# A change to a kernel

A Trainium2 kernel in raw Bass. Each change is traced through the code before it is run; then its result is given, and at the end why.

## The inputs

From the reference program:

~~~python
D_MODEL = 1024
BATCH = 1
SEQ = 1024
DEPTH = 1
CHUNK = 64
D_MIX = D_MODEL
D_MLSTM = D_MIX // 2
D_POOL = D_MIX - D_MLSTM
N_MLSTM_HEADS = 4
HEAD_DIM = D_MLSTM // N_MLSTM_HEADS
POOL_WINDOWS = (2, 4, 8, 16)
N_POOL_GROUPS = len(POOL_WINDOWS)
POOL_GROUP_DIM = D_POOL // N_POOL_GROUPS
CONV_WIDTH = 4
D_FF = 4 * D_MODEL
OFF_Q = 0
OFF_K = OFF_Q + D_MLSTM
OFF_V = OFF_K + D_MLSTM
OFF_G = OFF_V + D_MLSTM
OFF_O = OFF_G + 2 * N_MLSTM_HEADS
OFF_P = OFF_O + D_MLSTM
D_IN = OFF_P + D_POOL
ALPHA = (2.0 * DEPTH) ** 0.25
BETA = (8.0 * DEPTH) ** -0.25
LN_EPS = 1e-5
_first_inputs = first_inputs
_narrow_inputs = first_inputs
N_META = 16
Q_BLOCK = 128
D_CONV = 512
CONV_WIDTH_2 = 31
N_HEADS = 8
QK_NOPE = 64
QK_ROPE = 32
V_HEAD = 64
D_ATTN = N_HEADS * V_HEAD
Q_LORA = 384
KV_LORA = 256
ROPE_THETA = 10000.0
D_MIX_2 = D_CONV + D_ATTN
D_IN_2 = 2 * D_CONV + Q_LORA + KV_LORA + QK_ROPE
D_FF_2 = 2816
FFN_CONV_WIDTH = 3
EPS = 1e-6
NEG = -1e30
D_MIX_3 = 2 * D_MODEL
def setup_inputs(seed=0):
    out = dict(first_inputs(seed))
    for name, value in second_inputs(seed + 1).items():
        if name != "x":
            out[name + "_2"] = value
    for name, value in third_inputs(seed + 2).items():
        if name != "x":
            out[name + "_3"] = value
    return out
def setup_inputs(seed=0):
    import zlib
    import numpy as np
    out = dict(_drawn_inputs(seed))
    spreads = {}
    factors = {}
    for name, (base, spread) in spreads.items():
        noise = np.random.default_rng([zlib.crc32(name.encode()), seed]).standard_normal(out[name].shape)
        drawn = base * np.exp(spread * noise) if base else spread * noise
        out[name] = __import__('jax').numpy.asarray(drawn.astype(out[name].dtype))
    for name, factor in factors.items():
        out[name] = (out[name] * factor).astype(out[name].dtype)
    return out
~~~

## The kernel

This version passes the check below. Parts that the changes do not touch are left out, as marked.

~~~python
from contextlib import ExitStack
import numpy as np
import concourse.bass as bass
from concourse import mybir
P = 128
S = 1024
D = 1024
DC = D // P
META = 16
WIDE = 1044
F32, F32R = mybir.dt.float32, mybir.dt.float32r
ACT, ALU, AX = mybir.ActivationFunctionType, mybir.AluOpType, mybir.AxisListType
ALPHA = 2.0 ** 0.25
LN_EPS, EPS = 1e-5, 1e-6
BLOCKS = 8
TWO = [(0, 512), (512, 512)]
THREE = [(0, 348), (348, 348), (696, 348)]
FFN2 = [(14, 342), (356, 342), (698, 342)]
H1, FF1 = 4, 32
OFF_G, OFF_O, OFF_P = 1536, 1544, 2056
CONV1 = 4
H2, QK, NOPE, ROPE = 8, 96, 64, 32
CONV2, FF2, CONV3 = 31, 22, 3
H3, CHUNK = 4, 64
OFF3 = dict(u=0, v=1024, gate=2048, q=3072, k=3584, bv=4096, bgate=5120, lr=6144)
N_BLOCKS = (
# ... lines 27 to 30 left out
N_TILES = -(-N_BLOCKS // BLOCKS)
VECTORS = [
# ... lines 33 to 38 left out
VCOL = {}
for _name, _n in VECTORS:
    VCOL[_name] = sum(n for _, n in VECTORS[:len(VCOL)])
N_VEC = sum(n for _, n in VECTORS)
class Engine:
    def __init__(self, sem):
        self.sem, self.count, self.steps, self.waited = sem, 0, [], {}
    def wait(self, after):
        for token in after:
            if token is None:
                continue
            if isinstance(token, list):
                self.wait(token)
                continue
            sem, value = token
            if self.waited.get(sem.name, 0) < value:
                self.waited[sem.name] = value
                self.steps.append(lambda e, sem=sem, value=value: e.wait_ge(sem, value))
    def run(self, step, after=()):
        self.wait(after)
        self.steps.append(step)
    def do(self, step, after=()):
        self.wait(after)
        self.count += 1
        self.steps.append(lambda e: step(e).then_inc(self.sem, 1))
        return (self.sem, self.count)
    def last(self):
        return (self.sem, self.count) if self.count else None
    def emit(self, e):
        for step in self.steps:
            step(e)
class Dma:
    def __init__(self, engine, sem):
        self.engine, self.sem, self.count = engine, sem, 0
    def start(self, out, in_, after=()):
        self.count += 16
        self.engine.run(lambda e: e.dma_start(out() if callable(out) else out,
                                              in_() if callable(in_) else in_).then_inc(self.sem, 16), after)
        return (self.sem, self.count)
class Program:
    def __init__(self, nc, ctx, dram):
# ... lines 80 to 99 left out
        self.ps = ctx.enter_context(nc.psum_tensor("psum", [P, 8, 512], F32))
# ... lines 101 to 111 left out
    def sem(self, name):
        return self.ctx.enter_context(self.nc.semaphore(name))
    def sbuf(self, name, shape, dt=F32, ctx=None):
        return (ctx or self.ctx).enter_context(self.nc.sbuf_tensor(name, shape, dt))
    def everything(self):
        return [e.last() for e in (self.pe, self.dve, self.act, self.pool)]
    def column(self, name, i):
        c = VCOL[name] + i
        return self.vec[:, c:c + 1]
    def activation(self, out, in_, func, after, bias=0.0, scale=1.0, accum=None):
        if accum is None:
            return self.act.do(lambda e: e.activation(out, in_, func, bias=bias, scale=scale), after)
        return self.act.do(lambda e: e.activation(out, in_, func, bias=bias, scale=scale, accum_out=accum), after)
    def copy(self, out, in_, after):
        return self.act.do(lambda e: e.copy(out, in_), after)
    def tt(self, out, a, b, op, after, eng=None):
        return (eng or self.dve).do(lambda e: e.tensor_tensor(out, a, b, op), after)
    def ts(self, out, a, s1, s2, op0, op1, after):
        if s2 is None:
            return self.dve.do(lambda e: e.tensor_scalar(out, a, s1, None, op0), after)
        return self.dve.do(lambda e: e.tensor_scalar(out, a, s1, s2, op0, op1), after)
    def stt(self, out, a, s, b, op0, op1, after):
        return self.dve.do(lambda e: e.scalar_tensor_tensor(out, a, s, b, op0, op1), after)
    def dcopy(self, out, in_, after):
        return self.dve.do(lambda e: e.tensor_copy(out, in_), after)
    def memset(self, out, value, after=()):
        return self.dve.do(lambda e: e.memset(out, value), after)
    def mm(self, products, after, transpose=False):
        def step(e):
            for out, lhsT, rhs, start, stop in products:
                if transpose:
                    ins = e.transpose(out, lhsT, rhs)
                else:
                    ins = e.matmul(out, lhsT, rhs, start=start, stop=stop, skip_group_check=True)
            return ins
        return self.pe.do(step, after)
# ... lines 148 to 161 left out
    def load_tile(self, n):
        if n < len(self.w_landed):
            return
        freed = self.w_ready[n - 3] if n >= 3 else None
        self.w_landed.append(self.w_dma[n % 3].start(self.w_raw[n % 3][:, :, :], self.dram["w"][n], [freed]))
# ... lines 167 to 169 left out
        banks = range(first, first + width)
# ... lines 171 to 174 left out
        token = None
# ... lines 176 to 181 left out
                def step(e, whi=self.w_hi[tile % 3][:, at, :], wlo=self.w_lo[tile % 3][:, at, :],
                         out=self.ps[:, first + i, 0:m], xhi=hi(k)[:, t0:t0 + m], xlo=lo(k)[:, t0:t0 + m],
                         first_k=k == 0, last_k=last_k):
                    e.matmul(out, whi, xhi, start=first_k, stop=False, skip_group_check=True)
                    e.matmul(out, whi, xlo, start=False, stop=False, skip_group_check=True)
                    return e.matmul(out, wlo, xhi, start=False, stop=last_k, skip_group_check=True)
# ... lines 188 to 203 left out
    def product(self, *args):
        self.jobs.append(self.product_steps(*args))
    def pump(self, n):
        while n > 0 and self.jobs:
            try:
                next(self.jobs[0])
                n -= 1
            except StopIteration:
                self.jobs.pop(0)
    def drain(self, keep=0):
        while len(self.jobs) > keep:
            for _ in self.jobs.pop(0):
                pass
    def take_slot(self):
        first = 3 * self.slot
        self.slot = (self.slot + 1) % 2
        return [first, first + 1, first + 2]
    def free(self, banks, token):
        for b in banks:
            self.bank_free[b] = token
    def x_parts(self):
        return (lambda k: self.x_hi[:, k, :]), (lambda k: self.x_lo[:, k, :])
    def split(self, src, k, t0, t1, after, hi=None, lo=None, eng=None):
        hi, lo = self.x_hi if hi is None else hi, self.x_lo if lo is None else lo
        high = self.copy(hi[:, k, t0:t1], src, after)
        return self.tt(lo[:, k, t0:t1], src, hi[:, k, t0:t1].bitcast(F32), ALU.subtract, [high, after], eng)
    def split_scaled(self, src, column, k, t0, t1, after, grid=lambda t: t):
        hi, lo = grid(self.x_hi[:, k, t0:t1]), grid(self.x_lo[:, k, t0:t1])
        high = self.activation(hi, src, ACT.Copy, after, scale=column)
        return self.stt(lo, src, column, hi.bitcast(F32), ALU.mult, ALU.subtract, [high, after])
    def ones_product(self, view, pieces, banks, after):
        return self.mm([(self.ps[:, b, 0:m], self.ones[:, :], view[:, t0:t0 + m], True, True)
                        for b, (t0, m) in zip(banks, pieces)], [after, self.const, [self.bank_free[b] for b in banks]])
    def inverse_root(self, out, scratch, sums, n, eps, after, factor=None):
        eps_col = self.tiny[:, 0:1] if eps == LN_EPS else self.tiny[:, 1:2]
        a = self.activation(out, sums, ACT.Ln, [after, self.const], bias=eps_col, scale=1.0 / n)
        b = self.activation(out, out, ACT.Exp, [a], scale=-0.5)
        c = self.tt(scratch, out, out, ALU.mult, [b])
        d = self.stt(scratch, sums, n * eps, scratch, ALU.add, ALU.mult, [c])
        e = self.ts(scratch, scratch, -0.5 / n, 1.5, ALU.mult, ALU.add, [d])
        return self.tt(out, out, scratch, ALU.mult, [e])
    def norm(self, xs, ready, pieces, n, eps, scratch, squares, banks=(0, 1, 2), center=False, after=None, fill=0):
        view = lambda t: t[:, pieces[0][0]:pieces[-1][0] + pieces[-1][1]]
        grid = lambda t: view(t).rearrange("p (a b) -> p a b", a=len(pieces))
        banks = list(banks)[:len(pieces)]
        sums = self.ps[:, banks[0]:banks[0] + len(pieces), 0:pieces[0][1]]
        rstd, mean, tmp = scratch
        if center:
            x, r = xs[0], ready[0]
            if len(xs) > 1:
                x = tmp
                r = self.tt(view(tmp), view(xs[0]), view(xs[1]), ALU.add, [ready[0], ready[1], after])
                for y, s in zip(xs[2:], ready[2:]):
                    r = self.tt(view(tmp), view(tmp), view(y), ALU.add, [r, s])
            s = self.ones_product(x, pieces, banks, r)
            self.pump(fill)
            m = self.activation(grid(mean), sums, ACT.Copy, [s, self.dve.last(), after], scale=1.0 / n)
            self.free(banks, m)
            ready = [self.tt(view(x), view(x), view(mean), ALU.subtract, [m, r, s]) for x, r in zip(xs, ready)]
        sums_of = Moments(self, squares[0], squares[1:] + (tmp,) if isinstance(squares, tuple) else list(squares[1:]) + [tmp],
                          len(xs), view, [after, self.dve.last()])
        for x, r in zip(xs, ready):
            sums_of.square(view(x), r)
        s = self.ones_product(squares[0], pieces, banks, sums_of.token)
        self.pump(fill)
        rs = self.inverse_root(grid(rstd), grid(tmp), sums, n, eps, [s, self.dve.last(), after])
        self.free(banks, rs)
        return rs, ready
def layer_norm(p, xs, ready, sums_token, mean, rstd, tmp, squares, n, eps, apply, after, fill=0):
    used = [after] * len(squares)
    centred, roots, turn = {}, [], 0
# ... lines 275 to 290 left out
        root = p.inverse_root(rstd[:, cols], tmp[:, cols], p.ps[:, 6 + i, :], n, eps, [roots[i], after])
# ... lines 292 to 296 left out
class Moments:
    def __init__(self, p, total, squares, n, view=lambda t: t, after=None):
        self.p, self.total, self.squares, self.view, self.token, self.i = p, total, squares, view, None, 0
        self.used, self.after = [after] * len(squares), after
    def square(self, x, ready, scale=1.0):
        p, i = self.p, self.i
        self.i += 1
        if i == 0:
            self.token = p.activation(self.view(self.total), x, ACT.Square, [ready, self.after], scale=scale)
            return
        r = i % len(self.squares)
        sq = self.view(self.squares[r])
        c = p.activation(sq, x, ACT.Square, [ready, self.used[r]], scale=scale)
        self.token = self.used[r] = p.tt(self.view(self.total), self.view(self.total), sq, ALU.add, [c, self.token])
def block_of(name, k, cols):
    return (name, k * P, P, [(0, cols, P)] if isinstance(cols, int) else cols)
FILL = (20, 2, 8)
def layer_1(p):
    nc, dram, ps = p.nc, p.dram, p.ps
# ... lines 316 to 334 left out
    T = [p.res[:, i, :] for i in range(8)] + [work[:, i, :] for i in range(7)]
# ... lines 336 to 343 left out
    def take_gates(view, banks, tok):
        return p.ts(gts[0:36, :], ps[0:36, banks[0]:banks[0] + 2, :], gate_bias[0:36, :], None, ALU.add, None, [tok, const])
# ... lines 346 to 356 left out
    A, B, M, AM = work[0:4, 3, 0:S], row_b[0:4, 0:S], row_m[0:4, 0:S], row_am[0:4, 0:S]
# ... lines 358 to 370 left out
            def take(view, banks, tok, n=n):
                if n == "o":
                    e = p.activation(o_sig[h % 2][:, 0:S], view, ACT.Sigmoid, [tok, state["o"][h % 2]])
                elif n == "v":
                    e = p.copy(v_f[:, 0:S], view, [tok, state["v_f"], res_free])
                else:
                    e = p.copy((q_in if n == "q" else k_in)[:, 3:3 + S], view, [tok, state["q_in"], res_free])
                out[n] = e
                return e
# ... lines 380 to 405 left out
        for row, dst, tok in ((M, m_bc, mt), (AM, floor, amt)):
# ... lines 407 to 423 left out
            def scores(i):
                j, t0, w = blocks[i]
                bank = 4 + i % 2
                return p.mm([(ps[:, bank, 0:w], k_t[:, j * P:(j + 1) * P], q_t[:, t0:t0 + w], True, True)],
                            [ready, p.bank_free[bank]])
            def weights(i, n):
                j, t0, w = blocks[i]
                pr = prob[:, (n % 2) * 512:(n % 2) * 512 + w]
                c = p.ts(pr, m_bc[:, t0:t0 + w], b_cols[:, j, h:h + 1], 0.0, ALU.subtract, ALU.max, [m_tok, cols, state["prob"][n % 2]])
                return pr, p.activation(pr, pr, ACT.Exp, [c], scale=-1.0)
# ... lines 434 to 500 left out
        banks = [4 + 2 * (g % 2), 5 + 2 * (g % 2)]
        t = p.mm([(ps[:, banks[i], :], w_pool[:, g, :], mix[:, 4 + g, i * 512:(i + 1) * 512], True, True) for i in range(2)],
                 [pooled[g], const, p.bank_free[banks[0]], p.bank_free[banks[1]]])
        view, scale = ps[:, banks[0]:banks[0] + 2, :], p.column("pool_scale", g)
        grid = lambda t: t.rearrange("p (a b) -> p a b", a=2)
# ... lines 506 to 509 left out
    free = p.everything()
# ... lines 511 to 518 left out
        def take(view, banks, tok, m=m):
            c = p.stt(real(m), real(m), ALPHA, view, ALU.mult, ALU.add, [tok, x_back[m // 2]])
            r_ready.append(c)
            if m == 1:
                p.tt(total, real(0), real(1), ALU.add, [r_ready, free])
            elif m > 1:
                p.tt(total, total, real(m), ALU.add, [c, (p.dve.sem, p.dve.count - 1)])
            return c
# ... lines 527 to 532 left out
    def apply(k, i, cols, x, r, after):
        c = p.stt(x, x, p.column("ln1_g", k), r, ALU.mult, ALU.mult, after)
        c = p.activation(x, x, ACT.Identity, [c], bias=p.column("ln1_b", k))
        x1[k][i] = p.split(x, k, cols.start, cols.stop, [c, old])
# ... lines 537 to 548 left out
    def hidden(j):
        def take(view, banks, tok):
            r = tmp[:, j % 2, :]
            e = p.activation(r, view, ACT.Relu, [tok, t_used[j % 2]])
            c = p.tt(r, r, r, ALU.mult, [e])
            c = p.split(r, j % 6, 0, S, [c, h_used[j % 6]], h_hi, h_lo)
            h_ready[j] = t_used[j % 2] = c
            return e
        p.product([block_of("w_ff1", k, j * P) for k in range(8)], hi, lo, TWO, x1, take)
        p.drain()
    def project(g):
        ks = range(4 * g, 4 * g + 4)
        for m in range(8):
            def take(view, banks, tok, m=m):
                out = real(m)
                c = p.stt(out, out, ALPHA if g == 0 else 1.0, view, ALU.mult, ALU.add, [tok, acc[m], x1[m]])
                acc[m] = c
                if g == FF1 // 4 - 1 and m:
                    p.tt(total[:, :], real(0) if m == 1 else total[:, :], real(m), ALU.add, [c, acc[0], (p.dve.sem, p.dve.count - 1), switch])
                return c
# ... lines 569 to 577 left out
                hidden(4 * g + j)
        if g + 1 < FF1 // 4:
            hidden(4 * g + 4)
            hidden(4 * g + 5)
        project(g)
    summed = p.ones_product(total[:, :], TWO, [4, 5], p.dve.last())
    switch = p.everything()
    ctx.close()
    return acc, summed, switch
FILL2 = (12, 6, 1, 1)
LAG = 2
def layer_2(p, acc, summed, switch):
    nc, dram, ps = p.nc, p.dram, p.ps
    hi, lo = p.x_parts()
    real = lambda k: p.res[:, k, META:META + S]
    grid = lambda t: t.rearrange("p (a b) -> p a b", a=3)
    ctx = ExitStack()
    mix = p.sbuf("mix_2", [P, 8, WIDE], ctx=ctx)
    u_pad = p.sbuf("u_padded", [P, 4, CONV2 - 1 + WIDE], ctx=ctx)
    work = p.sbuf("work_2", [P, 4, WIDE], ctx=ctx)
    small = p.sbuf("v_and_probs_of_meta", [P, 3, P], ctx=ctx)
    col = p.sbuf("softmax_columns", [P, 4, 4], ctx=ctx)
    pair_out = p.sbuf("pair_out", [P, 2, P], ctx=ctx)
    M = [mix[:, i, :] for i in range(8)]
    meta_dma = Dma(p.sp, p.sem("meta_landed"))
    meta = meta_dma.start(p.res[:, :, 0:META], dram["meta"], switch)
    pad = [p.memset(p.res[:, :, META + S:WIDE], 0.0, switch)]
    pad += [p.memset(x[:, :, META + S:WIDE].bitcast(F32), 0.0, switch) for x in (p.x_hi, p.x_lo)]
    edges = [p.split_scaled(p.res[:, k, 0:META], p.column("mix_norm_g_2", k), k, 0, META, [meta, switch]) for k in range(8)]
    mean, rstd, tmp, total, part = M[0], M[1], M[2], M[3], M[4]
    meta_sq = part[:, 0:8 * META].rearrange("p (k t) -> p k t", k=8)
    c = p.activation(meta_sq, p.res[:, :, 0:META], ACT.Square, [meta, switch])
    e = p.dve.do(lambda e: e.tensor_reduce(total[:, 0:META], part[:, 0:8 * META].rearrange("p (k t) -> p t k", k=8), AX.X, ALU.add), [c])
    total_ends = [e, p.memset(total[:, META + S:WIDE], 0.0, switch)]
    h_ready, x_ready = [PerPiece([None] * 2) for _ in range(8)], [PerPiece([None] * 3) for _ in range(8)]
# ... lines 613 to 615 left out
    def apply(k, i, cols, x, r, after):
        c = p.stt(x, x, p.column("ln2_g", k), r, ALU.mult, ALU.mult, after)
        c = h_ready[k][i] = p.activation(x, x, ACT.Identity, [c], bias=p.column("ln2_b", k))
        s = p.split_scaled(x, p.column("mix_norm_g_2", k), k, META + cols.start, META + cols.stop, [c, switch])
        if i == 0:
            x_ready[k][0] = [s, edges[k]]
# ... lines 622 to 632 left out
    free = [spilled, x_ready]
    T = [p.res[:, i, :] for i in range(8)] + [work[:, i, :] for i in range(4)]
    rope_t, sig, rms = T[6], T[7], T[8]
    rope_dma = Dma(p.sp, p.sem("rope_landed"))
    rope = rope_dma.start(rope_t, dram["rope"], free)
    zeros = p.memset(u_pad[:, :, 0:CONV2 - 1], 0.0, switch)
    def rms_of(total, ready, n, out, scratch, after):
        banks = p.take_slot()
        t = p.ones_product(total, THREE, banks, ready)
        r = p.inverse_root(grid(out), grid(scratch), ps[:, banks[0]:banks[0] + 3, 0:348], n, EPS, [t, after])
        p.free(banks, r)
        return r
    mix_rms = []
    def need_rms():
        if not mix_rms:
            mix_rms.append(rms_of(total, totals, D, rms, tmp, [x_ready, p.dve.last()]))
    def leave(out, rows=slice(0, P)):
        def take(view, banks, tok):
            need_rms()
            return p.tt(grid(out)[rows], ps[rows, banks[0]:banks[0] + 3, 0:348], grid(rms)[rows], ALU.mult, [tok, mix_rms, free])
        return take
    def w_in(cols, take):
        p.product([block_of("w_in_2", k, cols) for k in range(8)], hi, lo, THREE, x_ready, take)
        p.drain()
        return p.dve.last()
    def compressed(first, n, total):
        m = Moments(p, total, [T[10]], n, after=p.dve.last())
        for i in range(first, first + n):
            m.square(T[i], w_in(1024 + i * P, leave(T[i])))
            fill(FILL2[1])
        return m
    def normed(m, first, n, name):
        r = rms_of(T[9], m.token, n * P, T[11], T[10], p.dve.last())
        return [p.stt(T[i], T[i], p.column(name, i - first), T[11], ALU.mult, ALU.mult, [r]) for i in range(first, first + n)]
    steps = []
    conv_token = [None] * 4
    def conv_step(c, j, u_ready):
        src = u_pad[:, c, j:j + WIDE]
        w = p.column("conv_w_2", j * 4 + c)
        if j == 0:
            conv_token[c] = p.ts(M[c], src, w, p.column("conv_b_2", c), ALU.mult, ALU.add, [u_ready, zeros, mix_rms, x_ready])
        else:
            conv_token[c] = p.stt(M[c], src, w, M[c], ALU.mult, ALU.add, [conv_token[c]])
    def fill(n):
        for _ in range(min(n, len(steps))):
            steps.pop(0)()
    last = [None]
    for c in range(4):
        def take_gate(view, banks, tok):
            need_rms()
            e = p.tt(grid(sig), view, grid(rms), ALU.mult, [tok, mix_rms, free, last])
            s = p.activation(sig, sig, ACT.Sigmoid, [e])
            last[0] = p.tt(sig, sig, rms, ALU.mult, [s])
            return e
        def take_a(view, banks, tok, c=c):
            last[0] = p.tt(grid(u_pad[:, c, CONV2 - 1:]), view, grid(sig), ALU.mult, [tok, last, switch])
            return last[0]
        w_in(512 + c * P, take_gate)
        w_in(c * P, take_a)
        steps += [lambda c=c, j=j, r=last[0]: conv_step(c, j, r) for j in range(CONV2)]
        fill(FILL2[0])
    kv_m = compressed(3, 2, T[9])
    k_rot = T[5]
    def rotate(out, banks, tok, after):
        x = lambda a, b: ps[a:b, banks[0]:banks[0] + 3, 0:348]
        c = p.tt(grid(out)[64:96], x(96, 128), grid(rope_t)[96:128], ALU.mult, [tok, rope, after])
        d = p.tt(x(64, 96), x(64, 96), grid(rope_t)[64:96], ALU.mult, [tok, rope])
        return p.tt(grid(out)[64:96], grid(out)[64:96], x(64, 96), ALU.add, [c, d])
    def take_rotary(view, banks, tok):
        c = rotate(k_rot, banks, tok, free)
        return p.tt(k_rot[64:96, :], k_rot[64:96, :], rms[64:96, :], ALU.mult, [c, mix_rms])
    rot_ready = w_in([(64, 1664, 32), (96, 1680, 16), (112, 1664, 16)], take_rotary)
    parts_in = [None] * 5
    parts_in[3:5] = normed(kv_m, 3, 2, "kv_norm_g_2")
    q_m = compressed(0, 3, T[9])
    fill(FILL2[1])
    parts_in[0:3] = normed(q_m, 0, 3, "q_norm_g_2")
    old = p.pe.last()
    parts = [None] * 5
    for i in (3, 4, 0, 1, 2):
        parts[i] = p.split(T[i], i, 0, WIDE, [parts_in[i], old])
    slots = [T[i] for i in (0, 1, 2, 3, 4, 7, 8, 9, 10, 11)]
    keys, q_t, v_f, v_t = slots[0:2], slots[2:4], slots[4], slots[5]
    probs, probs_t = slots[6:8], slots[8:10]
    v_meta, pt_meta = small[:, 0, :], [small[:, 1, :], small[:, 2, :]]
    start = p.everything()
    zm = p.memset(small[:, :, :], 0.0, switch)
    st = dict(scored=start, v_f=start, v_t=start, probs=[start, start], probs_t=[start, start], out=[start, start])
    SCALE = QK ** -0.5
    kv_part = lambda part: lambda k: part[:, 3 + k, :]
    def pair_keys(j):
        out = []
        def take(view, banks, tok):
            for i in range(2):
                out.append(p.copy(grid(keys[i])[0:64], ps[64 * i:64 * i + 64, banks[0]:banks[0] + 3, 0:348], [tok, st["scored"]]))
                out.append(p.dcopy(keys[i][64:96, :], k_rot[64:96, :], [rot_ready, st["scored"]]))
            return out[2]
        p.product([("w_ukv_2", k * P, P, [(0, 2 * j * P, 64), (64, (2 * j + 1) * P, 64)]) for k in range(2)],
                  kv_part(p.x_hi), kv_part(p.x_lo), THREE, parts[3:5], take)
        p.drain()
        return out
    def pair_values(j):
        out = []
        def take(view, banks, tok):
            out.append(p.copy(grid(v_f), view, [tok, st["v_f"]]))
            return out[0]
        p.product([("w_ukv_2", k * P, P, [(0, 2 * j * P + 64, 64), (64, (2 * j + 1) * P + 64, 64)]) for k in range(2)],
                  kv_part(p.x_hi), kv_part(p.x_lo), THREE, parts[3:5], take)
        p.drain()
        return out
# ... lines 743 to 755 left out
    def queries(h, i):
        c = h * QK
        out = []
        def take(view, banks, tok):
            e = p.copy(grid(q_t[i])[0:64], ps[0:64, banks[0]:banks[0] + 3, 0:348], [tok, st["scored"]])
            out.extend([e, rotate(q_t[i], banks, tok, st["scored"])])
            return out
        p.product([("w_uq_2", k * P, P, [(0, c, 64), (64, c + 64, 32), (96, c + 80, 16), (112, c + 64, 16)]) for k in range(3)],
                  hi, lo, THREE, parts[0:3], take)
        p.drain()
        return out
    tiles = [(0, META, META)] + [(META + i * P, P, META + (i + 1) * P) for i in range(8)]
    count = [0]
    def score(j, i, hh, ready):
        q0, used, nk = tiles[i]
        banks = [0, 1, 2] if nk > 1024 or (2 * i + hh) % 2 == 0 else [3, 4]
        b = banks[0]
        t = p.mm([(ps[:, b + n // 512, 0:min(512, nk - n)], q_t[hh][0:QK, q0:q0 + P], keys[hh][0:QK, n:n + min(512, nk - n)], True, True)
                  for n in range(0, nk, 512)], [ready, [p.bank_free[x] for x in banks]])
        st["scored"] = t
        r = count[0] % 2
        cc = col[:, count[0] % 4, :]
        count[0] += 1
        flat = ps[:, b:b + len(banks), :].rearrange("p a b -> p (a b)")
        c = t
        if i:
            c = p.memset(flat[0:64, nk - 64:nk], -1e30, [t])
        c = p.dve.do(lambda e: e.tensor_reduce(cc[:, 0:1], flat[:, 0:nk], AX.X, ALU.max), [c, t])
        c = p.ts(cc[:, 1:2], cc[:, 0:1], -SCALE, None, ALU.mult, None, [c])
        ex = p.activation(probs[r][:, 0:nk], flat[:, 0:nk], ACT.Exp, [c, st["probs"][r]], bias=cc[:, 1:2], scale=SCALE, accum=cc[:, 2:3])
        p.free(banks, ex)
        inv = p.dve.do(lambda e: e.reciprocal(cc[:, 3:4], cc[:, 2:3]), [ex])
        return dict(j=j, i=i, hh=hh, r=r, cc=cc, ex=ex, inv=inv)
    def turn(s):
        pr, pt, r = probs[s["r"]], probs_t[s["r"]], s["r"]
        n_full = (tiles[s["i"]][2] - META) // P
        out = []
        for g in range(0, n_full, 4):
            bank = 6 + (g // 4) % 2
            n = min(4, n_full - g)
            t = p.mm([(ps[:, bank, x * P:(x + 1) * P], pr[:, META + (g + x) * P:META + (g + x + 1) * P], p.ident[:, :], True, True)
                      for x in range(n)], [s["ex"], p.bank_free[bank]], transpose=True)
            e = (p.copy if g == 0 else p.dcopy)(pt[:, g * P:(g + n) * P], ps[:, bank, 0:n * P], [t, st["probs_t"][r]])
            p.free([bank], e)
            out.append(e)
        t = p.mm([(ps[0:META, 7, 0:P], pr[:, 0:META], p.ident[:, :], True, True)], [s["ex"], p.bank_free[7]], transpose=True)
        e = p.dcopy(pt_meta[r][0:META, :], ps[0:META, 7, 0:P], [t, st["probs_t"][r], zm])
        p.free([7], e)
        st["probs"][r] = t
        s["turned"] = out + [e]
    def weigh(j, s, ready):
        i, hh, r = s["i"], s["hh"], s["r"]
        q0, used, nk = tiles[i]
        pt, n_full = probs_t[r], (nk - META) // P
        v = slice(64 * hh, 64 * hh + 64)
        o = ps[:, 5, 0:64]
        t = p.mm([(o, pt_meta[r], v_meta[:, v], True, n_full == 0)] +
                 [(o, pt[:, x * P:(x + 1) * P], v_t[:, x * P + v.start:x * P + v.stop], False, x == n_full - 1) for x in range(n_full)],
                 [s["turned"], ready, p.bank_free[5]])
        st["probs_t"][r] = st["v_t"] = t
        c = p.ts(pair_out[:, i % 2, v], o, s["cc"][:, 3:4], None, ALU.mult, None, [t, s["inv"], st["out"][i % 2]])
        p.free([5], c)
        halves.append(c)
    def turn_back(j, s):
        q0, used, nk = tiles[s["i"]]
        back = ps[:, 5, P:2 * P]
        t = p.mm([(back, pair_out[:, s["i"] % 2, :], p.ident[:, :], True, True)], [halves[-2:], p.bank_free[5]], transpose=True)
        st["out"][s["i"] % 2] = t
        e = p.copy(mix[:, 4 + j, q0:q0 + used], back[:, 0:used], [t, x_ready, mix_rms])
        p.free([5], e)
        o_ready[j].append(e)
    A = [u_pad[:, c, 0:WIDE] for c in range(4)]
    u = dict()
    def ones_of(total, ready):
        banks = p.take_slot()
        return banks, p.ones_product(total, THREE, banks, ready)
    def after_conv():
        c = p.tt(A[0], M[0], M[1], ALU.add, conv_token)
        c = p.tt(A[0], A[0], M[2], ALU.add, [c])
        u["c"] = p.tt(A[0], A[0], M[3], ALU.add, [c])
    def u_mean():
        banks, t = ones_of(A[0], u["c"])
        m = p.activation(grid(A[1]), ps[:, banks[0]:banks[0] + 3, 0:348], ACT.Copy, [t, u["c"]], scale=1.0 / (4 * P))
        p.free(banks, m)
        u["m"] = [m, t]
        u["moments"] = Moments(p, A[0], [A[2]], 4, after=[t, m, u["c"]])
    def u_centre(c):
        t = p.tt(M[c], M[c], A[1], ALU.subtract, [u["m"], conv_token])
        u["moments"].square(M[c], t)
    def u_root():
        u["r"] = rms_of(A[0], u["moments"].token, 4 * P, A[1], A[2], p.dve.last())
        u["moments"] = Moments(p, A[0], [A[2]], 4, after=[u["r"]])
    def u_silu(c):
        t = p.tt(M[c], M[c], A[1], ALU.mult, [u["r"]])
        t = p.activation(M[c], M[c], ACT.Silu, [t], scale=p.column("conv_ln_g_2", c), bias=p.column("conv_ln_b_2", c))
        u["moments"].square(M[c], t)
    def u_rms():
        u["r"] = rms_of(A[0], u["moments"].token, 4 * P, A[1], A[2], p.dve.last())
        u["c"] = [p.stt(M[c], M[c], p.column("conv_out_g_2", c), A[1], ALU.mult, ALU.mult, [u["r"]]) for c in range(4)]
    steps += [after_conv, u_mean] + [lambda c=c: u_centre(c) for c in range(4)] + [u_root] + [lambda c=c: u_silu(c) for c in range(4)] + [u_rms]
    m_ready, halves, o_ready = [], [], [[] for _ in range(4)]
    pads = p.memset(mix[:, 4:8, META + S:WIDE], 0.0, [x_ready, mix_rms])
    o_moments = None
    ready = [pair_keys(0), queries(0, 0), queries(1, 1)]
    values = turn_values(pair_values(0))
    values_in = None
    items = [(j, i, hh) for j in range(H2 // 2) for i in range(9) for hh in range(2)]
    turned = []
    def finish(s):
        nonlocal values
        j = s["j"]
        weigh(j, s, values)
        if s["hh"]:
            turn_back(j, s)
            if s["i"] == 8 and j < 3:
                values = turn_values(values_in)
    current = score(*items[0], ready)
    for n, (j, i, hh) in enumerate(items):
        following = None
        if n + 1 < len(items):
            if items[n + 1][0] > j:
                ready = [pair_keys(j + 1), queries(2 * j + 2, 0), queries(2 * j + 3, 1)]
                values_in = pair_values(j + 1)
            following = score(*items[n + 1], ready)
        if len(turned) == LAG:
            finish(turned.pop(0))
        turn(current)
        turned.append(current)
        fill(FILL2[2] if i < 3 else FILL2[3])
        current = following
        if (j, i, hh) == (3, 1, 1):
            fill(len(steps))
            old = p.pe.last()
            o_moments = Moments(p, A[3], [A[2]], 4, after=p.dve.last())
            steps += [lambda k=k: m_ready.append(p.split(M[k], k, 0, WIDE, [u["c"], old])) for k in range(4)]
            for k in range(3):
                steps += [lambda k=k: o_moments.square(M[4 + k], [o_ready[k], pads]),
                          lambda k=k: m_ready.append(p.split_scaled(M[4 + k], p.column("attn_out_g_2", k), 4 + k, 0, WIDE, [o_ready[k], pads, old]))]
    for s in turned:
        finish(s)
    fill(len(steps))
    m_ready.append(p.split_scaled(M[7], p.column("attn_out_g_2", 3), 7, 0, WIDE, [o_ready[3], pads, old]))
    o_moments.square(M[7], [o_ready[3], pads])
    done = p.everything()
    back = [Dma(p.sp, p.sem(f"h0_back{i}")) for i in range(4)]
    h_back = [back[i].start(p.res[:, 2 * i:2 * i + 2, :], dram["spill_2"][:, 2 * i:2 * i + 2, :], [done, spilled]) for i in range(4)]
    o_rms = []
    h1, turn_tmp = [], A[2]
    h_moments = Moments(p, T[8], [T[9]], 8, after=done)
    for m in range(8):
        def take_u(view, banks, tok, m=m):
            h1.append(p.tt(grid(p.res[:, m, :]), grid(p.res[:, m, :]), view, ALU.add, [tok, h_back[m // 2]]))
            return h1[m]
        def take_o(view, banks, tok, m=m):
            if m == 0:
                o_rms.append(rms_of(A[3], o_moments.token, 4 * P, A[0], A[1], done))
            e = p.tt(grid(turn_tmp), view, grid(A[0]), ALU.mult, [tok, o_rms, h1[m], p.dve.last()])
            h1[m] = p.tt(p.res[:, m, :], p.res[:, m, :], turn_tmp, ALU.add, [e])
            h_moments.square(p.res[:, m, :], h1[m])
            return e
# ... lines 916 to 920 left out
    old = p.pe.last()
    n_ready = [p.split_scaled(p.res[:, k, :], p.column("ffn_norm_g_2", k), k, 0, WIDE, [h1[k], old]) for k in range(8)]
    banks = p.take_slot()
    moments_ready = h_moments.token
    t = p.ones_product(T[8], THREE, banks, moments_ready)
    sums = ps[:, banks[0]:banks[0] + 3, 0:348]
# ... lines 927 to 929 left out
    RING = 5
# ... lines 931 to 933 left out
    conv = p.sbuf("up_conv_2", [P, 2, S], ctx=ctx)
    ffn_rms = p.sbuf("ffn_rms", [P, WIDE], ctx=ctx)
    scratch = up[:, :, :].rearrange("p a b -> p (a b)")[:, 0:WIDE]
# ... lines 937 to 948 left out
            def take(view, banks, tok, i=i):
                e = p.tt(tri(up[:, i, :]), view, tri(ffn_rms[:, META - 2:META + S]), ALU.mult, [tok, up_free[i], ffn_rms_ready])
                chunk = i * FF2 + j
                w = lambda tap: p.column("ffn_conv_w_2", tap * 44 + chunk)
                c = p.ts(conv[:, i, :], up[:, i, 0:S], w(0), p.column("ffn_conv_b_2", chunk), ALU.mult, ALU.add, [e, conv_free[i]])
                c = p.stt(conv[:, i, :], up[:, i, 1:S + 1], w(1), conv[:, i, :], ALU.mult, ALU.add, [c])
                c = p.stt(conv[:, i, :], up[:, i, 2:S + 2], w(2), conv[:, i, :], ALU.mult, ALU.add, [c])
                up_free[i] = c
                if i == 0:
                    c = p.activation(conv[:, 0, :], conv[:, 0, :], ACT.Silu, [c])
                got.append(c)
                return e
# ... lines 961 to 970 left out
            def take(view, banks, tok, m=m):
                c = acc[m] = p.tt(real(m), real(m), view, ALU.add, [tok, acc[m], n_ready[m]])
                if last:
                    m1.square(real(m), c)
                    m2.square(real(m), c, scale=p.column("final_norm_g_2", m))
                    x_ready[m] = p.split_scaled(real(m), gains[:, m:m + 1], m, 0, S, [c, old, gain_ready])
                return c
# ... lines 978 to 990 left out
        last = ks is groups[-1]
# ... lines 992 to 997 left out
    moments = [p.ones_product(conv[:, 0, :], TWO, [4, 5], m1.token), p.ones_product(conv[:, 1, :], TWO, [6, 7], m2.token)]
# ... lines 999 to 1001 left out
def layer_3(p, acc, x_ready, moments, switch, out):
    nc, dram, ps = p.nc, p.dram, p.ps
    hi, lo = p.x_parts()
    real = lambda k: p.res[:, k, META:META + S]
    grid = lambda t: t.rearrange("p (a b) -> p a b", a=2)
# ... lines 1007 to 1013 left out
    M = [mix[:, i, :] for i in range(8)]
    W = [work[:, i, :] for i in range(7)]
# ... lines 1016 to 1028 left out
    free = [spilled, x_in, switch]
    T = [p.res[:, i, 0:S] for i in range(8)]
    def w_in(col, take, n=P):
        p.product([block_of("w_in_3", k, col if n == P else [(0, col, n)]) for k in range(8)], hi, lo, TWO, x_ready, take)
    def scaled(out, func, after, told):
        def take(view, banks, tok):
            e = p.tt(grid(out), view, grid(rms2), ALU.mult, [tok, scale_ready, after])
            told(p.activation(out, out, func, [e]) if func else e)
            return e
        return take
# ... lines 1039 to 1042 left out
    total, mean, root = W[3], W[4], T[0]
    v_ready, summed = {}, [None]
    def told_v(g):
        def told(tok):
            v_ready[g] = tok
            if g:
                summed[0] = p.tt(total, M[0] if g == 1 else total, M[g], ALU.add, [v_ready[0], tok, summed[0], scale_ready])
        return told
# ... lines 1051 to 1056 left out
    def gate_products(g):
        r = g % 2
        w_in(OFF3["u"] + g * P, scaled(u_g[r], ACT.Gelu, gates_used[r], lambda t: u_tok.update({g: t})))
        w_in(OFF3["gate"] + g * P, scaled(s_g[r], ACT.Silu, gates_used[r], lambda t: s_tok.update({g: t})))
# ... lines 1061 to 1068 left out
    def apply(g, i, cols, x, r, after):
        c = p.stt(x, x, p.column("a_ln_g_3", g), r, ALU.mult, ALU.mult, after)
        v_done[g][i] = p.activation(x, x, ACT.Identity, [c], bias=p.column("a_ln_b_3", g))
    layer_norm(p, M, v_ready, s, mean, root, W[1], [T[3], T[4]], D, EPS, apply, [free, p.dve.last()], fill=2)
# ... lines 1073 to 1108 left out
    SCALE = P ** -0.5
    TAU = 1.0 / 16.0
    b_ready = []
    st = dict(q=[start, spilled_a], v_f=start, v0=start, v1=start, done=start, gates=start)
    got = {}
    def tell(name):
        return lambda tok: got.update({name: tok})
    def q_and_k(h):
        w_in(OFF3["q"] + h * P, scaled(q_in, None, st["q"], tell(("q", h))))
        w_in(OFF3["k"] + h * P, scaled(k_in, None, st["q"], tell(("k", h))))
    def v_product(h, i):
        w_in(OFF3["bv"] + (2 * h + i) * P, scaled(v_f, None, st["v_f"], tell(("v", h, i))))
    def gate_product(h, i, dst):
        w_in(OFF3["bgate"] + (2 * h + i) * P, scaled(dst, ACT.Silu, st["gates"], tell(("g", h, i))))
    def turn_v(h, i, dst):
        out = []
        for half in range(2):
            t = p.mm([(ps[:, 6 + half, n * P:(n + 1) * P], v_f[:, (4 * half + n) * P:(4 * half + n + 1) * P], p.ident[:, :], True, True)
                      for n in range(4)], [got["v", h, i], p.bank_free[6 + half]], transpose=True)
            c = p.copy(dst[:, half * 512:(half + 1) * 512], ps[:, 6 + half, :], [t, st["done"]])
            p.free([6 + half], c)
            out.append(c)
        st["v_f"] = t
        return out
# ... lines 1133 to 1180 left out
        def update(c):
            n, rows = c // 2, slice(64 * (c % 2), 64 * (c % 2) + 64)
            t = p.mm([(ps[:, 7, i * P:(i + 1) * P], kd_tok[rows, n * P:(n + 1) * P], v[rows, n * P:(n + 1) * P], True, True)
                      for i, v in enumerate((v0, v1))], [ready, p.bank_free[7]])
            if c == 0:
                s = p.dcopy(state(1), ps[:, 7, 0:256], [t, done])
            else:
                s = p.stt(state(c + 1), state(c), ends[:, c:c + 1], ps[:, 7, 0:256], ALU.mult, ALU.add,
                          [t, s_ready[c], decay, s_used.get(c - 3)])
            p.free([7], s)
            s_ready[c + 1] = s
        def masked_scores(n):
            bank = 4 + n % 2
            cols = slice(n * P, (n + 1) * P)
            t = p.mm([(ps[:, bank, 0:P], ke[:, cols], qe[:, cols], True, True)], [ready, p.bank_free[bank]])
            tri = pair[:, n % 2, :]
            c1 = p.tt(tri[0:64, 0:64], ps[0:64, bank, 0:64], p.upper[0:64, 0:64], ALU.mult, [t, z, pair_used[n % 2]])
            c2 = p.tt(tri[64:128, 64:128], ps[64:128, bank, 64:128], p.upper[64:128, 64:128], ALU.mult, [t, z])
            p.free([bank], c2)
            return [c1, c2]
# ... lines 1201 to 1247 left out
        def take(view, banks, tok, m=m):
            ready.append(p.copy(grid(y[m]), view, [tok, operand[8 + m]]))
            return ready[m]
# ... lines 1251 to 1258 left out
    scratch = p.sbuf("last_scratch", [P, 5, S], ctx=ctx)
# ... lines 1260 to 1271 left out
def run_layers(p, out):
    result = layer_1(p)
    result = layer_2(p, *result)
    layer_3(p, *result, out)
    assert len(p.blocks) == N_BLOCKS and not p.jobs, (len(p.blocks), N_BLOCKS)
# ... lines 1277 to 1283 left out
            def _(e):
                p.sp.emit(e)
            @block.tensor
            def _(e):
                p.pe.emit(e)
            @block.vector
            def _(e):
                p.dve.emit(e)
            @block.scalar
            def _(e):
                p.act.emit(e)
            @block.gpsimd
            def _(e):
                p.pool.emit(e)
    return p.blocks
def weight_array(blocks, inputs):
    w = np.zeros((N_TILES, P, BLOCKS, P), np.float32)
    for i, (name, row, rows, cols) in enumerate(blocks):
        src = inputs[name][0]
        for to, start, n in cols:
            w[i // BLOCKS, 0:rows, i % BLOCKS, to:to + n] = src[row:row + rows, start:start + n]
    return w
# ... lines 1306 to 1318 left out
def kernel(**inputs):
# ... lines 1320 to 1338 left out
    dram = {k: nc.dram_tensor(f"{k}_dram", v.shape, mybir.dt.from_np(v.dtype), kind="ExternalInput").ap()
            for k, v in arrays.items()}
    dram["w"] = nc.dram_tensor("w_dram", (N_TILES, P, BLOCKS, P), F32, kind="ExternalInput").ap()
    for name in ("spill_2", "spill_3", "spill_a"):
        dram[name] = nc.dram_tensor(name, (P, DC, WIDE), F32).ap()
    out = nc.dram_tensor("out_dram", (DC, P, S), F32, kind="ExternalOutput").ap()
# ... lines 1345 to 1349 left out
~~~

## The check

Each version is built for the chip and then run in the instruction-level simulator with its race detector on. The run must end, and the outputs must be finite and agree with the reference within bounds. A version can fail by a data race, a semaphore race, a deadlock, NaN or inf, wrong values, a read of memory that it has not written, or a refusal by the build. The simulator fills memory that was never written with NaN and refuses most reads of bytes that still belong to an earlier tile.

## Change 1, to the kernel above

~~~diff
--- before.py
+++ after.py
@@ -234,11 +234,15 @@
     def ones_product(self, view, pieces, banks, after):
         return self.mm([(self.ps[:, b, 0:m], self.ones[:, :], view[:, t0:t0 + m], True, True)
                         for b, (t0, m) in zip(banks, pieces)], [after, self.const, [self.bank_free[b] for b in banks]])
-    def inverse_root(self, out, scratch, sums, n, eps, after, factor=None):
+    def inverse_root(self, out, scratch, sums, n, eps, after):
+        guess = self.root_guess(out, sums, n, eps, after)
+        return self.root_newton(out, scratch, sums, n, eps, [guess])
+    def root_guess(self, out, sums, n, eps, after):
         eps_col = self.tiny[:, 0:1] if eps == LN_EPS else self.tiny[:, 1:2]
         a = self.activation(out, sums, ACT.Ln, [after, self.const], bias=eps_col, scale=1.0 / n)
-        b = self.activation(out, out, ACT.Exp, [a], scale=-0.5)
-        c = self.tt(scratch, out, out, ALU.mult, [b])
+        return self.activation(out, out, ACT.Exp, [a], scale=-0.5)
+    def root_newton(self, out, scratch, sums, n, eps, after):
+        c = self.tt(scratch, out, out, ALU.mult, after)
         d = self.stt(scratch, sums, n * eps, scratch, ALU.add, ALU.mult, [c])
         e = self.ts(scratch, scratch, -0.5 / n, 1.5, ALU.mult, ALU.add, [d])
         return self.tt(out, out, scratch, ALU.mult, [e])
@@ -584,8 +588,9 @@
     switch = p.everything()
     ctx.close()
     return acc, summed, switch
-FILL2 = (12, 6, 1, 1)
+FILL2 = dict(conv=(12, 12, 8, 0), comp=7, att=(0, 1, 1, 1, 1, 1, 2, 2, 2))
 LAG = 2
+LATE = 2
 def layer_2(p, acc, summed, switch):
     nc, dram, ps = p.nc, p.dram, p.ps
     hi, lo = p.x_parts()
@@ -659,7 +664,7 @@
         m = Moments(p, total, [T[10]], n, after=p.dve.last())
         for i in range(first, first + n):
             m.square(T[i], w_in(1024 + i * P, leave(T[i])))
-            fill(FILL2[1])
+            fill(FILL2["comp"])
         return m
     def normed(m, first, n, name):
         r = rms_of(T[9], m.token, n * P, T[11], T[10], p.dve.last())
@@ -677,20 +682,22 @@
         for _ in range(min(n, len(steps))):
             steps.pop(0)()
     last = [None]
-    for c in range(4):
+    def convolved(c):
         def take_gate(view, banks, tok):
             need_rms()
             e = p.tt(grid(sig), view, grid(rms), ALU.mult, [tok, mix_rms, free, last])
             s = p.activation(sig, sig, ACT.Sigmoid, [e])
             last[0] = p.tt(sig, sig, rms, ALU.mult, [s])
             return e
-        def take_a(view, banks, tok, c=c):
+        def take_a(view, banks, tok):
             last[0] = p.tt(grid(u_pad[:, c, CONV2 - 1:]), view, grid(sig), ALU.mult, [tok, last, switch])
             return last[0]
         w_in(512 + c * P, take_gate)
         w_in(c * P, take_a)
-        steps += [lambda c=c, j=j, r=last[0]: conv_step(c, j, r) for j in range(CONV2)]
-        fill(FILL2[0])
+        steps.extend([lambda j=j, r=last[0]: conv_step(c, j, r) for j in range(CONV2)])
+        fill(FILL2["conv"][c])
+    convolved(0)
+    convolved(1)
     kv_m = compressed(3, 2, T[9])
     k_rot = T[5]
     def rotate(out, banks, tok, after):
@@ -705,8 +712,9 @@
     parts_in = [None] * 5
     parts_in[3:5] = normed(kv_m, 3, 2, "kv_norm_g_2")
     q_m = compressed(0, 3, T[9])
-    fill(FILL2[1])
     parts_in[0:3] = normed(q_m, 0, 3, "q_norm_g_2")
+    convolved(2)
+    convolved(3)
     old = p.pe.last()
     parts = [None] * 5
     for i in (3, 4, 0, 1, 2):
@@ -784,8 +792,7 @@
         c = p.ts(cc[:, 1:2], cc[:, 0:1], -SCALE, None, ALU.mult, None, [c])
         ex = p.activation(probs[r][:, 0:nk], flat[:, 0:nk], ACT.Exp, [c, st["probs"][r]], bias=cc[:, 1:2], scale=SCALE, accum=cc[:, 2:3])
         p.free(banks, ex)
-        inv = p.dve.do(lambda e: e.reciprocal(cc[:, 3:4], cc[:, 2:3]), [ex])
-        return dict(j=j, i=i, hh=hh, r=r, cc=cc, ex=ex, inv=inv)
+        return dict(j=j, i=i, hh=hh, r=r, cc=cc, ex=ex)
     def turn(s):
         pr, pt, r = probs[s["r"]], probs_t[s["r"]], s["r"]
         n_full = (tiles[s["i"]][2] - META) // P
@@ -813,7 +820,9 @@
                  [(o, pt[:, x * P:(x + 1) * P], v_t[:, x * P + v.start:x * P + v.stop], False, x == n_full - 1) for x in range(n_full)],
                  [s["turned"], ready, p.bank_free[5]])
         st["probs_t"][r] = st["v_t"] = t
-        c = p.ts(pair_out[:, i % 2, v], o, s["cc"][:, 3:4], None, ALU.mult, None, [t, s["inv"], st["out"][i % 2]])
+        cc = s["cc"]
+        inv = p.dve.do(lambda e: e.reciprocal(cc[:, 3:4], cc[:, 2:3]), [s["ex"]])
+        c = p.ts(pair_out[:, i % 2, v], o, s["cc"][:, 3:4], None, ALU.mult, None, [t, inv, st["out"][i % 2]])
         p.free([5], c)
         halves.append(c)
     def turn_back(j, s):
@@ -842,17 +851,25 @@
     def u_centre(c):
         t = p.tt(M[c], M[c], A[1], ALU.subtract, [u["m"], conv_token])
         u["moments"].square(M[c], t)
-    def u_root():
-        u["r"] = rms_of(A[0], u["moments"].token, 4 * P, A[1], A[2], p.dve.last())
+    def u_sums():
+        u["banks"], u["sums"] = ones_of(A[0], u["moments"].token)
+    def u_guess():
+        u["view"] = ps[:, u["banks"][0]:u["banks"][0] + 3, 0:348]
+        u["guess"] = p.root_guess(grid(A[1]), u["view"], 4 * P, EPS, [u["sums"], p.dve.last()])
+    def u_newton():
+        u["r"] = p.root_newton(grid(A[1]), grid(A[2]), u["view"], 4 * P, EPS, [u["guess"], u["sums"]])
+        p.free(u["banks"], u["r"])
         u["moments"] = Moments(p, A[0], [A[2]], 4, after=[u["r"]])
     def u_silu(c):
         t = p.tt(M[c], M[c], A[1], ALU.mult, [u["r"]])
         t = p.activation(M[c], M[c], ACT.Silu, [t], scale=p.column("conv_ln_g_2", c), bias=p.column("conv_ln_b_2", c))
         u["moments"].square(M[c], t)
-    def u_rms():
-        u["r"] = rms_of(A[0], u["moments"].token, 4 * P, A[1], A[2], p.dve.last())
-        u["c"] = [p.stt(M[c], M[c], p.column("conv_out_g_2", c), A[1], ALU.mult, ALU.mult, [u["r"]]) for c in range(4)]
-    steps += [after_conv, u_mean] + [lambda c=c: u_centre(c) for c in range(4)] + [u_root] + [lambda c=c: u_silu(c) for c in range(4)] + [u_rms]
+    def u_gain(c):
+        u.setdefault("c", []).append(p.stt(M[c], M[c], p.column("conv_out_g_2", c), A[1], ALU.mult, ALU.mult, [u["r"]]))
+    pause = lambda: None
+    root = [pause, u_sums, u_guess, u_newton]
+    each = lambda f: [lambda c=c: f(c) for c in range(4)]
+    steps += [after_conv, pause, u_mean] + each(u_centre) + root + each(u_silu) + root + [lambda: u.pop("c")] + each(u_gain)
     m_ready, halves, o_ready = [], [], [[] for _ in range(4)]
     pads = p.memset(mix[:, 4:8, META + S:WIDE], 0.0, [x_ready, mix_rms])
     o_moments = None
@@ -881,13 +898,15 @@
             finish(turned.pop(0))
         turn(current)
         turned.append(current)
-        fill(FILL2[2] if i < 3 else FILL2[3])
+        fill(FILL2["att"][i] if j < 3 else LATE)
         current = following
-        if (j, i, hh) == (3, 1, 1):
-            fill(len(steps))
+        if (j, i, hh) == (3, 0, 0):
             old = p.pe.last()
-            o_moments = Moments(p, A[3], [A[2]], 4, after=p.dve.last())
+            def o_start():
+                nonlocal o_moments
+                o_moments = Moments(p, A[3], [A[2]], 4, after=p.dve.last())
             steps += [lambda k=k: m_ready.append(p.split(M[k], k, 0, WIDE, [u["c"], old])) for k in range(4)]
+            steps.append(o_start)
             for k in range(3):
                 steps += [lambda k=k: o_moments.square(M[4 + k], [o_ready[k], pads]),
                           lambda k=k: m_ready.append(p.split_scaled(M[4 + k], p.column("attn_out_g_2", k), 4 + k, 0, WIDE, [o_ready[k], pads, old]))]
~~~

### Trace

1. The diff, in order:
- `inverse_root` is split into `root_guess` (two ACT steps) and `root_newton` (four DVE steps).
- `FILL2` becomes a dict, and `LATE = 2` is new.
- `compressed` fills 7 steps per product.
- The convolution loop becomes `convolved(c)`: 0 and 1 run before the compressed products, 2 and 3 after them (`sig`, `rms`, `u_pad`, M[0:4]).
- One `fill` is removed before the second `normed`.
- The reciprocal moves from `score` to `weigh` (`cc[:, 2:4]`).
- `u_root` becomes the separate steps `u_sums`, `u_guess`, `u_newton`; `u_rms` becomes the same three plus `u_gain` (A[0:3], three PSUM banks from `take_slot`).
- The attention loop fills `att[i]` steps, or `LATE` when j is 3. The forced `fill(len(steps))` at (3,1,1) goes, and the output steps are queued at (3,0,0), with `o_start` deferred.

2. `inverse_root` itself. The whole form still issues guess then newton at once. Its `factor` argument was unused in the printed callers. The DVE square waits on `[guess]`, as it waited on `[b]`. Closed for callers that use the whole form.

3. Moved convolutions. Do sources survive? `sig` is T[7] and `rms` is T[8]; `compressed` and `normed` write T[0:5], T[9], T[10], T[11]. `k_rot` is T[5] and rope is T[6]. None of these writes T[7] or T[8] before `convolved(3)`. `old = p.pe.last()` stands after `convolved(3)`, and `w_in` drains, so the splits that overwrite `x_hi` wait for these products. `start = p.everything()` follows, so T[7] and T[8] become slots only afterwards. M[3] is written only after `mix_rms`, which follows the read of `total`. Closed.

4. Reciprocal. Item m uses `col[:, m % 4]`. `weigh` for m is issued in iteration m+2, after `score(m+3)`, which uses another column. `score(m+4)` comes later on DVE, and its ACT accumulator write waits on a later DVE token `c`. The product waits on `inv`, and `inv` on `ex`. Closed.

5. Count of queued steps. Convolutions: 31-12=19; +31-12=38; two fills of 7 leave 24; three leave 3; +31-8=26; +31-0=57. The later list adds after_conv, pause, u_mean (3), centres (4), root (4), silu (4), root (4), pop (1), gains (4): 24. Total 81. Numbered: 58 after_conv, 60 u_mean, 61-64 centres, 65 pause, 66 u_sums, 67 guess, 68 newton, 69-72 silu, 73 pause, 74 u_sums, 75 guess, 76 newton, 77 pop, 78-81 gains.

6. Where they fall. One j below 3 runs 2·(0+1+1+1+1+1+2+2+2)=22 steps, so 22, 44, 66. In j=2 the last fill, at (2,8,1), runs steps 65 and 66: `u_sums`. The fill at (3,0,0) runs 67 and 68. Then (3,0,1) runs 69,70; (3,1,0) 71,72; (3,1,1) 73,74, the second `u_sums`; (3,2,0) 75,76. Each sum is therefore held in PSUM across one loop iteration up to its fill.

7. Are the banks reserved over that gap? `ones_product` waits for `bank_free` but sets nothing. The only release is `p.free(u["banks"], u["r"])` in `u_newton`. Between the two, `bank_free` still holds the token from before `u_sums`, so another user of those banks is not held back. In the old `rms_of`, sum, root and free were issued together.

8. Users in the first gap, iteration (3,0,0): `score` of (3,0,1) has `(2*i+hh)%2 == 1`, so banks [3,4]; `finish` of (2,8,0) runs `weigh` on bank 5; `turn` of (3,0,0) has n_full 0 and uses bank 7. Second gap, iteration (3,2,0): `score` of (3,2,1) has nk = 272, so [3,4]; `weigh` of (3,1,0) uses bank 5; `turn` uses 6 and 7. Banks 0 to 2 are untouched in both gaps; banks 3, 4, 5 are reused in both.

9. Which slots? `take_slot` gives 0-2 and 3-5 in turn. Between step 66 and step 74 the printed lines run no product, `rms_of` or `ones_of`: `u_silu`, `score`, `turn`, `weigh` and `turn_back` take none. `finish` of (2,8,1) calls `turn_values`, whose body is left out. Its printed siblings `turn` and `turn_v` name banks 6 and 7 directly, but this body is not guessed at. On the printed lines the two `u_sums` calls take opposite slots, so one of them holds banks 3, 4, 5.

10. Effect when the first holds 3-5. The ones matmuls write columns 0:348 of each. The score of (3,0,1) then overwrites bank 3 columns 0:16, and the first weigh matmul, with start True, overwrites bank 5 columns 0:64. The Trainium skill's PSUM page says a `first_mm` matmul overwrites its elements, and PE writes land in issue order. So `Ln` reads unnormalised attention sums, of either sign, for positions 696 to 759.

11. Effect when the second holds 3-5. The score of (3,2,1) overwrites bank 3 columns 0:272, and `p.memset(flat[0:64, nk-64:nk], -1e30, [t])` puts -1e30 in columns 208:272. `Ln` then gets a large negative argument.

12. Is it an unordered access instead? `u_guess` waits on `p.dve.last()`. That DVE position follows the reduce of the new scores and the `weigh` product, which wait on their PE writes. The exponential that reads the scores is earlier on the in-order ACT queue. So the guess reads after the overwrite, in order. `u_newton` waits for the guess, and its token then guards the banks. This is lost data rather than a detected race.

13. Remaining places. `u.pop("c")` finds the entry set by `after_conv`. After (3,0,0), 13+11=24 steps remain with 17 fills of 2, so all run. The first `o_moments.square` comes 19th, about ten items later; `o_ready[0]` to `o_ready[2]` are complete by then. `old` at (3,0,0) follows the last pair's products, so overwriting `x_hi` is guarded. `o_start` runs before the squares. Closed.

14. Weighing. The riskiest access is `u_guess` reading three banks that `u_sums` never claimed. With alternating slots, one of the two roots reads overwritten sums on every schedule. `Ln` sees negative arguments. Had the overwritten values all been positive, wrong values would remain. The doubt is whether the unseen `turn_values` takes a slot. The forecast is NaN.

Verdict before the run: it produces NaN or inf (chance of passing: 24 in 100).

### Result

The version produced NaN or inf.

~~~text
NonfiniteError: dt.float32@psum_set+1536:[[4096, 128], [512, 3], [1, 348]]_acted has 5015 nan elements, 3.752843630268199%
~~~

## Trying a fix

Step 10 found it: offset 1536 is 3 * 512, so `Ln` read banks 3 to 5. 5015 is about half of the 2048 + 8192 elements overwritten there in the first gap. A repair must hold the sums in banks untouched in both gaps; step 8 names 0 to 2.

~~~diff
--- before.py
+++ after.py
@@ -853,5 +853,6 @@
         u["moments"].square(M[c], t)
     def u_sums():
-        u["banks"], u["sums"] = ones_of(A[0], u["moments"].token)
+        u["banks"] = [0, 1, 2]
+        u["sums"] = p.ones_product(A[0], THREE, u["banks"], u["moments"].token)
     def u_guess():
         u["view"] = ps[:, u["banks"][0]:u["banks"][0] + 3, 0:348]
~~~

Both gaps follow a fill with hh equal to 1, so the one score issued inside each uses banks 3 and 4. The scores already in banks 0 to 2 are released by `ex`, for which the ones product waits, and `u_newton` releases the banks before the next even score. Two slot turns fewer leave the later parity alone. The remaining risk is a fault in the moved steps that the NaN hid; the traced orders make that unlikely. Chance of passing: 84 in 100.

The patched version passed the check.

The pass confirms that sums held in banks 0 to 2 survive both gaps; the patched version was not run on a chip. The patch cures the loss on this schedule and keeps the split steps. It gives up the alternating slots for these sums. The try's "must" is too strict: issuing sum, guess and newton in one step, as `rms_of` did, would also leave no writer between them, at the price of the split. `u_sums` still claims nothing, so other counts in `FILL2` or `LATE` could put a score with hh 0, which writes bank 0, into a gap.

## Why change 1 failed

A bank has to be claimed, or its live elements left unwritten by every other step, while its data is live. The rule comes from the code: `ones_product` waits on `bank_free` but sets no token. Before the change `rms_of` issued sum, root and free together, so no other matmul could come between. On a chip the sums would be lost too: the Trainium skill's page on PSUM says a `first_mm` matmul overwrites data. The chip's value for such a logarithm is not run.

The trace in hindsight. The forecast and cause were right; steps 6, 7 and 10 decided it and step 12 explained why no race came first. Step 8 is false in "banks 3, 4, 5 are reused in both": nk is 16 and 272, so the scores write only bank 3, `weigh` writes bank 5, and bank 4 is written in neither gap. Step 14 is false in "on every schedule", since counts that put `u_sums`, `u_guess` and `u_newton` into one fill leave no other matmul between them. Step 9 left open the body of `turn_values`.

The result points to the first root as the one on banks 3 to 5, since 5015 is about half of the 10240 elements overwritten in the first gap, while the second gap would overwrite 43008 elements, 4096 of them with step 11's fill of -1e30. The second root then likely had banks 0 to 2, which its gap leaves alone. The patched version puts both roots there.

To carry over. When a helper that fills PSUM, reads it and frees it is cut into separately queued steps, check that the banks are claimed before the first step returns. Where they are not, list which instructions are issued between the steps and which banks they write.
